# A change to a kernel

A Trainium2 kernel in raw Bass for eight cores. Each change is traced through the code before it is run; then its result is given, and at the end why.

## The inputs

From the reference program:

~~~python
D_MODEL = 1024
BATCH = 16
SEQ = 2048
DEPTH = 1
DEC_BATCH = 8
DEC_SEQ = 64
PAST_LEN = 4096
QBLK = 128
SB_HEADS = 8
SB_HEAD_DIM = 128
SB_WIDTH = SB_HEADS * SB_HEAD_DIM
POOL_WINDOWS = (2, 4, 8, 16)
POOL_GROUPS = len(POOL_WINDOWS)
POOL_WIDTH = D_MODEL
POOL_GROUP_DIM = POOL_WIDTH // POOL_GROUPS
POOL_BUF = max(POOL_WINDOWS) - 1
IN_COLS = 4 * SB_WIDTH + 2 * POOL_WIDTH + 2 * D_MODEL
EPS = 1e-6
def setup_inputs(seed: int = 0) -> dict:
    key = jax.random.key(seed)
    ks = jax.random.split(key, 13)
    f = jnp.float32
    nrm = lambda k, s, sc: jax.random.normal(k, s, f) * sc
    return {
        "x_prompt": nrm(ks[0], (BATCH, SEQ, D_MODEL), 1.0),
        "x_sample": nrm(ks[1], (DEC_BATCH, DEC_SEQ, D_MODEL), 1.0),
        "cache_k": nrm(ks[2], (DEPTH, DEC_BATCH, PAST_LEN, SB_HEADS, SB_HEAD_DIM), 1.0),
        "cache_v": nrm(ks[3], (DEPTH, DEC_BATCH, PAST_LEN, SB_HEADS, SB_HEAD_DIM), 1.0),
        "state_pool": nrm(ks[4], (DEPTH, DEC_BATCH, POOL_BUF, POOL_WIDTH), 1.0),
        "norm_g": 1.0 + nrm(ks[5], (DEPTH, D_MODEL), 0.05),
        "w_in": nrm(ks[6], (DEPTH, D_MODEL, IN_COLS), D_MODEL ** -0.5),
        "w_pool": nrm(ks[7], (DEPTH, POOL_GROUPS, POOL_GROUP_DIM, POOL_GROUP_DIM), POOL_GROUP_DIM ** -0.5),
        "pool_scale": 1.0 + nrm(ks[8], (DEPTH, POOL_WIDTH), 0.1),
        "w_br_a": nrm(ks[9], (DEPTH, SB_WIDTH, D_MODEL), SB_WIDTH ** -0.5),
        "w_br_b": nrm(ks[10], (DEPTH, POOL_WIDTH, D_MODEL), POOL_WIDTH ** -0.5),
        "w_out": nrm(ks[11], (DEPTH, D_MODEL, D_MODEL), D_MODEL ** -0.5),
        "final_g": 1.0 + nrm(ks[12], (D_MODEL,), 0.05),
    }
~~~

## The kernel

This version passes the check below. Parts that the changes do not touch are left out, as marked.

~~~python
import contextlib
from dataclasses import dataclass
import numpy as np
import concourse.bass as bass
import concourse.mybir as mybir
from concourse.bass_utils import run_bass_kernel_spmd
F32 = mybir.dt.float32
BF16 = mybir.dt.bfloat16
I32 = mybir.dt.int32
AF = mybir.ActivationFunctionType
ALU = mybir.AluOpType
D = 1024
KC = 8
NH = 8
POOLBUF = 15
SCALE = 128.0 ** -0.5
EPS = 1e-6
MASKV = -240.0
NXS = 11
NXL = 3
NO = 6
GS = 8
HALVES = [{0: [], 1: [0], 2: [1], 3: [2], 4: [3], 5: [4], 6: [5], 7: [6, 7]},
          {0: [0], 1: [1], 2: [2], 3: [3], 4: [4], 5: [5], 6: [], 7: [6, 7]}]
class Eng:
    def __init__(self, e):
        self.e = e
        self.had = {}
    def wait_ge(self, sem, value):
        if value > self.had.get(id(sem), 0):
            self.had[id(sem)] = value
            self.e.wait_ge(sem, value)
# ... lines 33 to 63 left out
def build_nc(NSEQ=2, T=2048, PAST=4096, DS=64):
    nc = bass.Bass("TRN2", target_bir_lowering=False)
    def IN(n, s):
        return nc.dram_tensor(n, s, F32, kind="ExternalInput").ap()
    def OUT(n, s):
        return nc.dram_tensor(n, s, F32, kind="ExternalOutput").ap()
# ... lines 70 to 90 left out
    TT = T // 128
    NPB = PAST // 128
    NCU = NPB // GS
    NQ = T // 512
    TX = T + DS
    LAST = NSEQ - 1
    offs = {"at": 16512}
    def alloc(name, shape, dt):
        nb = 2 if dt == BF16 else 4
        for d in shape[1:]:
            nb *= d
        at = (offs["at"] + 31) // 32 * 32
        offs["at"] = at + nb
        assert offs["at"] <= 229376, name
        return nc.alloc_sbuf_tensor_at(name, shape, dt, offset=at)
    ident_bf = alloc("ident_bf", [128, 128], BF16)
# ... lines 107 to 120 left out
    W = [alloc("W%d" % i, [128, KC, 4, 128], BF16) for i in range(3)]
    hT = alloc("hT", [128, KC, TX], BF16)
    GAT = alloc("GAT", [128, KC, TX], BF16)
    gb_at = (offs["at"] + 31) // 32 * 32
    GBT = alloc("GBT", [128, KC, TX], BF16)
# ... lines 126 to 128 left out
    kT = [alloc("kT0", [128, T], BF16)]
    vtok = [alloc("vtok0", [128, TT, 128], BF16)]
    kvst = [alloc("kvst%d" % i, [128, 2, 2, 128], F32) for i in range(2)]
    ktokb = alloc("ktokb", [128, 8, 128], BF16)
    part_b = offs["at"]
    U = alloc("U", [128, 2, 528], F32)
# ... lines 135 to 140 left out
    E = [alloc("E%d" % i, [128, 1024], F32) for i in range(2)]
# ... lines 142 to 148 left out
    kTc = [alloc("kTc%d" % i, [128, GS, 128], BF16) for i in range(NCU)]
    cst = [alloc("cst%d" % i, [128, GS, 128], BF16) for i in range(NCU)]
    offs["at"] = region
    wout = alloc("wout", [128, KC, D], BF16)
# ... lines 153 to 156 left out
    MT = alloc("MT", [128, KC, TX], BF16)
# ... lines 158 to 169 left out
    psZ = [nc.alloc_psum_tensor("psZ%d" % i, [128, 1024], F32) for i in range(2)]
    psO = nc.alloc_psum_tensor("psO", [128, 512], F32)
    psP = [nc.alloc_psum_tensor("psP%d" % i, [128, 512], F32) for i in range(3)]
    ps = [psZ[0][:, 0:512], psZ[0][:, 512:1024], psZ[1][:, 0:512], psZ[1][:, 512:1024], psO[:, :]] + [t[:, :] for t in psP]
    def pst(b):
        return ps[b].bitcast(BF16)
    def pst3(b):
        return pst(b).rearrange("p (k t) -> p k t", k=KC)
    w_in_v = w_in.rearrange("(kc p) c -> p kc c", p=128)
# ... lines 179 to 189 left out
    count = {}
    def tick(name):
        count[name] = count.get(name, 0) + 1
        return count[name] - 1
    def bank(b, signals=True):
        uses[b] += 1
        fills[b] += 1 if signals else 0
        return Use(b, uses[b] - 1, fills[b], b, uses[b] - 1)
    def z_bank(p, both):
        b = 2 * p
        uses[b] += 1
        fills[b] += 1
        if both:
            uses[b + 1] += 1
            return Use(b, uses[b] - 1, fills[b], b + 1, uses[b + 1] - 1)
        return Use(b, uses[b] - 1, fills[b], b, uses[b] - 1)
    def pj_bank():
        return bank(5 + tick("pj") % 3)
    def all_bank():
        return bank(tick("all") % 8)
    def add(kind, **kw):
        plan.append(Step(kind, **kw))
        return plan[-1]
    slot_units = [[], [], []]
    slot_next = [0, 0, 0]
    def new_unit(slot, src):
        q = slot_units[slot]
        u = Unit(slot, len(q), src, prev=q[-1] if q else None)
        q.append(u)
        return u
    PU, BU, MU = {}, {}, {}
# ... lines 221 to 228 left out
    def load_next(slot):
        if slot_next[slot] < len(slot_units[slot]):
            add("wload", u=slot_units[slot][slot_next[slot]])
            slot_next[slot] += 1
    stat_n = {"n": 0}
    def stat():
        stat_n["n"] += 1
        return (stat_n["n"] - 1) % 16
# ... lines 237 to 241 left out
    x_read = [(0, 0)] * (NXS + NXL)
    def plan_xin(s, tt, mt, w0=0):
        b = tick("xfirst") % NXS if s == 0 else NXS + tick("xlate") % NXL
        x_fill[b] += 1
        xin_q.append(add("xin", s=s, tt=tt, n=b, rows=128 if tt < TT else DS,
                         x=dict(fill=x_fill[b], mt=mt, sq=x_read[b][0], hn=x_read[b][1], w0=w0, pod=count.get("pout", 0))))
    def plan_stats(s, tt):
        xi = xin_q.pop(0)
        norm_q.append(add("nstat", s=s, tt=tt, rows=xi.rows, n=tick("norm"), j=stat(), x=dict(tr=tr_use, b=xi.n, fill=xi.x["fill"])))
        x_read[xi.n] = (0, count["norm"])
    def plan_square(k):
        xi = xin_q.pop(0)
        add("nsq", s=xi.s, tt=xi.tt, rows=xi.rows, n=tick("square"), j=k, x=dict(b=xi.n, fill=xi.x["fill"]))
        x_read[xi.n] = (count["square"], 0)
    def plan_norm(k):
        xi = xin_q.pop(0)
        norm_q.append(add("nmul", s=xi.s, tt=xi.tt, rows=xi.rows, n=tick("norm"), j=16 + k,
                          x=dict(tr=tr_use, b=xi.n, fill=xi.x["fill"], rs=count["factor"])))
        x_read[xi.n] = (0, count["norm"])
    def plan_turn(use=None):
        st = norm_q.pop(0)
        use = use or pj_bank()
        tr_use[st.n] = use
        tr_use["last"] = use
        add("ntr", s=st.s, tt=st.tt, rows=st.rows, n=st.n, use=use)
        add("norm_ev", s=st.s, tt=st.tt, rows=st.rows, use=use)
        hT_use[(st.s, st.tt)] = use
    ready = {}
    kvb_at = {}
    def group(kind, s, h, u, tc, t0, wd, key, last=False, j=0, **kw):
        hold = {}
        def first():
            hold["use"] = pj_bank()
            add(kind, s=s, h=h, u=u, tc=tc, t0=t0, wd=wd, half=0, j=j, use=hold["use"], x=dict(kw))
            if wd < 512:
                second()
        def second():
            add(kind, s=s, h=h, u=u, tc=tc, t0=t0, wd=wd, half=1, j=j, use=hold["use"], x=dict(kw))
            u.last = hold["use"]
            if last:
                load_next(u.slot)
        def evac():
            n = tick("kv") if kind == "skv" else 0
            add(kind + "_ev", s=s, h=h, tc=tc, t0=t0, wd=wd, j=j, n=n, use=hold["use"], x=dict(kw, kvb=kvb_at.get(n - 2, 0)))
            ready[key] = hold["use"]
        if wd < 512:
            return [("pe", 0.3, first), ("ev", 0.25, evac)]
        return [("pe", 0.87, first), ("pe", 0.87, second), ("ev", 0.7, evac)]
    def kv_group(s, h, u, t2, last):
        hold = {}
        def half(k):
            def f():
                if k == 0:
                    hold["use"] = pj_bank()
                add("kv", s=s, h=h, u=u, tt=2 * t2 + k, half=k, use=hold["use"])
                if k == 1:
                    u.last = hold["use"]
                    if last:
                        load_next(u.slot)
            return f
        def evac():
            n = tick("kv")
            add("kv_ev", s=s, h=h, tt=2 * t2, n=n, use=hold["use"], x=dict(kvb=kvb_at.get(n - 2, 0)))
            ready[("v", s, h, t2)] = kvb_at[n] = tick("kvb") + 1
        return [("pe", 0.87, half(0)), ("pe", 0.87, half(1)), ("ev", 0.7, evac)]
    def kt_group(s, h, g):
        hold = {}
        def tr():
            hold["use"] = pj_bank()
            add("kt", s=s, h=h, g=g, use=hold["use"], x=dict(src=ready[("v", s, h, 4 * g + 3)]))
        def evac():
            add("kt_ev", s=s, h=h, g=g, use=hold["use"])
            ready[("k", s, h, g)] = hold["use"]
        return [("pe!", 0.5, tr), ("ev", 0.7, evac)]
    def proj_groups(s, h):
        u = PU[(s, h)]
        out = []
        for tc in range(NQ):
            end = tc == NQ - 1 and s != LAST
            out.append(group("q", s, h, u, tc, 512 * tc, 512, ("q", s, h, tc)))
            out.append(kv_group(s, h, u, 2 * tc, False))
            out.append(kv_group(s, h, u, 2 * tc + 1, False))
            out.append(group("ga", s, h, u, tc, 512 * tc, 512, ("ga", s, h, tc), last=end))
            if tc % 2 == 1:
                out.append(kt_group(s, h, tc // 2))
        if s == LAST:
            out.append(group("q", s, h, u, NQ, T, DS, ("q", s, h, NQ)))
            out.append(group("sk", s, h, u, NQ, T, DS, ("sk", s, h)))
            out.append(group("ga", s, h, u, NQ, T, DS, ("ga", s, h, NQ)))
            out.append(group("skv", s, h, u, NQ, T, DS, ("skv", s, h), last=True))
        return out
    def b_chunks(s, half):
        cs = [(tc, 512 * tc, 512) for tc in range(NQ // 2 * (half % 2), NQ // 2 * (half % 2 + 1))]
        if s == LAST and half % 2 == 1:
            cs.append((NQ, T, DS))
        return cs
# ... lines 338 to 350 left out
                def pool(p=p, j=j, end=end):
                    x = dict(p, u=ready[("u", s, g, p["tc"], j)], lev=count.get("lev", 0), nfix=count.get("fix", 0),
                             zp_before=zp_of.get(p["n"] - 1), k=2 * p["n"] + j)
                    count["lev"] = x["lev"] + g + (1 if p["fix"] else 0)
                    if p["fix"]:
                        count["fix"] = x["nfix"] + 1
                    p["x%d" % j] = x
                    add("pool", s=s, g=g, j=j, x=x)
                    if end and j == 1:
                        load_next(u.slot)
                def pbf(p=p, j=j):
                    add("pbf", s=s, g=g, j=j, x=p["x%d" % j])
# ... lines 363 to 369 left out
                def zp(p=p, d=d, hold=hold):
                    hold["use"] = pj_bank()
                    zp_of[p["n"]] = hold["use"]
                    add("zp", s=s, g=g, j=d, use=hold["use"], x=p)
                def zpe(p=p, d=d, hold=hold):
                    add("zp_ev", s=s, g=g, j=d, use=hold["use"], x=dict(p, gb=gb_use[(s, 2 * g + d, p["tc"])]))
                    ready[("z", s)] = hold["use"]
# ... lines 377 to 386 left out
                def f(tc=tc, t0=t0, wd=wd, d=d):
                    use = pj_bank()
                    add("gb", s=s, u=u, j=d, g=g, t0=t0, wd=wd, use=use)
                    u.last = use
                    gb_use[(s, 2 * g + d, tc)] = use
# ... lines 392 to 394 left out
    def lump(s, h):
        x = dict(src=[ready[("ga", s, h, tc)] for tc in range(NQ + (1 if s == LAST else 0))])
        add("silu", s=s, h=h, wd=T + (DS if s == LAST else 0), x=x)
        silu_done[(s, h)] = tick("silu") + 1
        for half in HALVES[min(s, 1)][h]:
            for f in gate_groups(s, half):
                f()
    def head_pairs(s, h):
        out = []
        def unit(kb, a0, off, first, last):
            n = 512 - a0
            return dict(kb=kb, a0=a0, off=off, n=n, diag=kb >= 4 * c, dn=128, carry=not first, last=last, K=128, qn=n, groups=[kb])
# ... lines 407 to 415 left out
        if s == LAST:
            out.append(dict(kind="s", c=NQ, first=True, last=False, K=DS, n0=0, n1=DS,
                            units=[dict(kb=0, a0=0, off=0, n=DS, diag=True, dn=DS, carry=False, last=False, K=DS, qn=DS, groups=[0])]))
            for cu in range(0, NCU, 2):
                un = []
                for r in range(2):
                    grp = list(range(NPB - 1 - GS * (cu + r), NPB - 1 - GS * (cu + r + 1), -1))
                    un.append(dict(kb=0, a0=0, off=512 * r, n=512, diag=False, dn=0, carry=True, last=cu + r == NCU - 1, K=128,
                                   qn=DS, groups=grp, cu=cu + r))
                out.append(dict(kind="c", c=NQ, first=False, last=cu + 2 >= NCU, K=128, n0=0, n1=1024, units=un))
        for p in out:
            p.update(s=s, h=h)
# ... lines 428 to 433 left out
    def plan_attention(s):
        pairs = []
        for h in range(NH):
            pairs += head_pairs(s, h)
        S = len(pairs)
        p_base = count.get("pair", 0)
        first_of = {}
        for i, p in enumerate(pairs):
            first_of.setdefault(p["h"], i)
        chain = {}
        def a1(i):
            p = pairs[i]
            p["i"] = tick("pair")
            p["z"] = z_bank(p["i"] % 2, p["n1"] > 512)
            if p["first"]:
                chain["n"] = tick("chain")
                chain["u"] = 0
                add("zero", n=chain["n"], s=s, x=dict(hn=count["norm"], kind=p["kind"]))
            p["chain"] = chain["n"]
            for un in p["units"]:
                un["in"] = acc[p["chain"] % 2][chain["u"] % 3]
                un["out"] = acc[p["chain"] % 2][(chain["u"] + 1) % 3]
                chain["u"] += 1
            add("A1", x=p)
        def logw(i):
            p = pairs[i]
            for un in p["units"]:
                un["acc0"] = count.get("acc", 0)
                if not un["last"]:
                    count["acc"] = count.get("acc", 0) + 1
                if len(un["groups"]) > 1:
                    un["pre"] = tick("pre") + 1
            count["logw"] = count.get("logw", 0) + (2 if p["n1"] > 512 else 1)
            p["lw"] = pair_logw[p["i"]] = count["logw"]
            add("B", x=p)
            pair_acc[p["i"]] = count.get("acc", 0)
            if p["last"]:
                chain_end[p["chain"]] = (p["lw"], count.get("acc", 0))
        def av(i):
            p = pairs[i]
            if p["first"]:
                chain["o"] = bank(4, signals=False)
            p["o"] = chain["o"]
            add("C", x=p)
            if p["kind"] == "c" and p["last"]:
                cache_av[p["h"]] = p["i"] + 1
            if p["last"]:
                ready[("gat", s, p["c"])] = p["o"]
        def head_extras(h):
            gr = proj_groups(s, h + 1) if h + 1 < NH else []
            bg = [pool_groups(s, half) for half in HALVES[min(s, 1)][h]]
            flat = []
            for b in bg:
                flat += b
            out = []
            if not gr:
                return flat
            a = b = 0
            while a < len(gr) or b < len(flat):
                if b < len(flat) and b * max(len(gr) - 2, 1) <= a * len(flat):
                    out.append(flat[b])
                    b += 1
                elif a < len(gr):
                    out.append(gr[a])
                    a += 1
                else:
                    out.append(flat[b])
                    b += 1
            return out
        def cache_keys(h):
            for cu in range(NCU):
                add("cload", s=s, h=h, g=cu, j=0, x=dict(av=cache_av.get(h - 1), tr=tr_use["last"]))
        def cache_groups(s, h):
            out = []
            for cu in range(NCU):
                hold = {}
                def tr(cu=cu, hold=hold):
                    hold["use"] = pj_bank()
                    add("ct", s=s, h=h, g=cu, use=hold["use"])
                def evac(cu=cu, hold=hold):
                    add("ct_ev", s=s, h=h, g=cu, use=hold["use"])
                    ready[("kc", s, h, cu)] = hold["use"]
                    add("cload", s=s, h=h, g=cu, j=1, use=hold["use"])
                out.append([("pe", 0.5, tr), ("ev", 0.7, evac)])
            return out
        pe_q, ev_q = [], []
        state = {"spent": 0.0}
        def run_pe(target):
            while pe_q and state["spent"] < target - 0.2:
                eng, cost, f = pe_q.pop(0)
                if eng == "pe!":
                    while ev_q:
                        ev_q.pop(0)[2]()
                if eng != "ev" and eng != "bg":
                    f()
                    state["spent"] += cost
                else:
                    ev_q.append((eng, cost, f))
        def run_ev(budget):
            while pe_q and pe_q[0][0] in ("ev", "bg"):
                ev_q.append(pe_q.pop(0))
            while ev_q and budget > 0:
                eng, cost, f = ev_q.pop(0)
                f()
                budget -= cost
        def flush():
            while pe_q or ev_q:
                run_ev(1e9)
                if pe_q:
                    run_pe(state["spent"] + 0.3)
        def first_pool_weights():
            load_next(2)
            plan[-1].x = dict(hn=count["norm"], use=PU[(s, 0)].last)
            add("scales")
        lump(s, 0)
        window = {max(first_of[h] - 2, 0): h for h in range(NH)}
        start = 0
        total = 0.0
        a1(0)
        a1(1)
        add("E", x=pairs[0])
        add("SP", x=pairs[0])
        for i in range(S):
            h = pairs[i]["h"]
            if h == NH - 1 and i == first_of[h]:
                add("wout", s=s, x=dict(pair=p_base + i, kv=count["kv"]))
            if i in window:
                hw = window[i]
                ex = head_extras(hw)
                if s == LAST:
                    cg = cache_groups(s, hw)
                    for k, it in enumerate(cg):
                        ex.insert(min(len(ex), (6 + 3 * k) if hw < NH - 1 else 5 + 2 * k), it)
                    ex.insert(3 if hw < NH - 1 else 1, [("ev", 0.0, lambda hw=hw: cache_keys(hw))])
                if s == 0 and hw == 0:
                    ex.insert(5, [("bg", 0.0, first_pool_weights)])
                pe_q[:] = [pc for it in ex for pc in it]
                total = sum(pc[1] for pc in pe_q if pc[0] in ("pe", "pe!"))
                state["spent"] = 0.0
                start = i
                nh = (first_of[hw + 1] - 2 if hw + 1 < NH else S - 2) - start
            k = i - start
            if i + 1 < S:
# ... lines 577 to 581 left out
            if i + 1 < S:
                add("SP", x=pairs[i + 1])
            boundary = h + 1 < NH and i + 3 == first_of.get(h + 1, -1)
            if boundary:
                flush()
# ... lines 587 to 681 left out
    def run_pieces(pieces):
        for (eng, cost, f) in pieces:
            f()
    load_next(0)
    add("consts")
    for s in range(NSEQ):
# ... lines 688 to 699 left out
            def chunks_of(n):
                return len(prj) if n >= NQ else 4 * n + n // 2
# ... lines 702 to 723 left out
        else:
            add("seq", s=s, x=dict(out=last_out["u"]))
            for k, it in enumerate(prj):
                run_pieces(it)
                if k in (1, 2):
                    add("out_fin", x=late_outs[k - 1])
# ... lines 730 to 732 left out
        rest = plan_merge(s)
        late_outs = plan_out(s, s + 1 if s + 1 < NSEQ else None, *rest)
    totals = dict(count)
    st = contextlib.ExitStack()
    with st:
        def sem(name):
            return st.enter_context(nc.semaphore(name))
        full = [sem("bank%d_full" % b) for b in range(8)]
        free = [sem("bank%d_free" % b) for b in range(8)]
# ... lines 742 to 745 left out
        s_w = [sem("w%d_in" % i) for i in range(3)]
        s_uz = sem("uhist_zeroed")
        s_x = [sem("x%d_in" % i) for i in range(NXS + NXL)]
        s_square = sem("row_squares")
        s_factor = sem("row_factors")
        s_stat = sem("row_stats")
        s_hn = sem("hn_ready")
        s_spt = sem("spt_in")
        s_kvb = sem("kv_bf16")
        s_kv = [sem("kv%d_out" % i) for i in range(2)]
        s_c = [sem("cache%d_in" % i) for i in range(NCU)]
        s_silu = sem("silu_done")
        s_zero = sem("acc_zeroed")
        s_e = sem("exp_z")
        s_sp = sem("softplus")
        s_acc = sem("acc_added")
        s_tmp = sem("sums_added")
        s_pre = sem("sums_of_two")
        s_logw = sem("logw_ready")
# ... lines 765 to 779 left out
        def weights(w, u, cols):
            if u.slot == 0 and u.n == 0:
                for j in cols:
                    w.wait_ge(s_w0[j], 16)
            else:
                w.wait_ge(s_w[u.slot], 64 * (u.n if u.slot == 0 else u.n + 1))
        def y_stored(w, n):
            for i in range(NO):
                w.wait_ge(s_yo[i], 16 * ((n - i + NO - 1) // NO))
        def tensor(e):
            w = Eng(e)
            for p in plan:
# ... lines 792 to 811 left out
                elif p.kind in ("q", "ga", "sk", "u"):
                    col = {"q": 0, "sk": 1, "ga": 3, "u": p.j}[p.kind]
                    if p.half == 0:
                        t = hT_use[(p.s, min(4 * p.tc + 3, TT))]
                        weights(w, p.u, [col])
                        w.wait_ge(free[t.b], t.k + 1)
                        w.wait_ge(free[u.b], u.k)
                    for kc in range(4 * p.half, 4 * p.half + 4):
                        ins = e.matmul(ps[u.b][:, 0:p.wd], lhsT=W[p.u.slot][:, kc, col, :], rhs=hT[:, kc, p.t0:p.t0 + p.wd],
                                       start=kc == 0, stop=kc == KC - 1)
                    if p.half == 1:
                        ins.then_inc(full[u.b], 1)
                elif p.kind == "kv":
                    if p.half == 0:
                        weights(w, p.u, [1, 2])
                        w.wait_ge(free[u.b], u.k)
                    t = hT_use[(p.s, p.tt)]
                    w.wait_ge(free[t.b], t.k + 1)
                    for kc in range(KC):
                        ins = e.matmul(ps[u.b][:, 256 * p.half:256 * p.half + 256], lhsT=hT[:, kc, p.tt * 128:(p.tt + 1) * 128],
                                       rhs=W[p.u.slot][:, kc, 1:3, :].rearrange("p j c -> p (j c)"),
                                       start=kc == 0 and p.half == 0, stop=kc == KC - 1, skip_group_check=p.half == 1)
                    if p.half == 1:
                        ins.then_inc(full[u.b], 1)
                elif p.kind == "skv":
                    if p.half == 0:
                        w.wait_ge(free[u.b], u.k)
                    for kc in range(4 * p.half, 4 * p.half + 4):
                        ins = e.matmul(ps[u.b][0:DS, 0:256], lhsT=hT[:, kc, T:T + DS],
                                       rhs=W[p.u.slot][:, kc, 1:3, :].rearrange("p j c -> p (j c)"), start=kc == 0, stop=kc == KC - 1)
                    if p.half == 1:
                        ins.then_inc(full[u.b], 1)
                elif p.kind == "kt":
                    w.wait_ge(s_kvb, x["src"])
                    w.wait_ge(free[u.b], u.k)
                    for q in range(8):
                        ins = e.transpose(out=pst3(u.b)[:, q, :], in_=ktokb[:, q, :], identity=ident_bf[:])
                    ins.then_inc(full[u.b], 1)
                elif p.kind == "ct":
                    w.wait_ge(s_c[p.g], 16 * (2 * p.h + 1))
                    w.wait_ge(free[u.b], u.k)
                    for q in range(8):
                        ins = e.transpose(out=pst3(u.b)[:, q, :], in_=cst[p.g][:, q, :], identity=ident_bf[:])
                    ins.then_inc(full[u.b], 1)
                elif p.kind == "gb":
                    weights(w, p.u, [])
                    w.wait_ge(free[u.b], u.k)
                    for kc in range(KC):
                        ins = e.matmul(ps[u.b][:, 0:p.wd], lhsT=W[p.u.slot][:, kc, 2 + p.j, :], rhs=hT[:, kc, p.t0:p.t0 + p.wd],
                                       start=kc == 0, stop=kc == KC - 1)
                    ins.then_inc(full[u.b], 1)
                elif p.kind == "zp":
                    n = x["wd"]
# ... lines 865 to 871 left out
                elif p.kind == "A1":
                    z, K, s, h = x["z"], x["K"], x["s"], x["h"]
                    zt = psZ[z.b // 2]
                    u = ready[("q", s, h, x["c"])]
                    w.wait_ge(free[u.b], u.k + 1)
                    for un in x["units"]:
                        off, a0, qn = un["off"], un["a0"], un["qn"]
                        if off < 512:
                            w.wait_ge(free[z.b], z.k)
                        else:
                            w.wait_ge(free[z.b2], z.k2)
                        if x["kind"] == "p":
                            q = qT[h % 2][:, x["c"] * 512 + a0:(x["c"] + 1) * 512]
                        else:
                            q = qTs[h % 2][:, :]
                        for g, kb in enumerate(un["groups"]):
                            if x["kind"] == "p":
                                u = ready[("k", s, h, kb // 8)]
                                w.wait_ge(free[u.b], u.k + 1)
                                k_ap = kT[h % 2][:, kb * 128:(kb + 1) * 128]
                            elif x["kind"] == "s":
                                u = ready[("sk", s, h)]
                                w.wait_ge(free[u.b], u.k + 1)
                                k_ap = kTs[h % 2][:, :]
                            else:
                                u = ready[("kc", s, h, un["cu"])]
                                w.wait_ge(free[u.b], u.k + 1)
                                k_ap = kTc[un["cu"]][:, kb % 8, :]
                            fst = g == 0 and (off in (0, 512) or (off == 128 and x["n0"] == 128))
                            ins = e.matmul(zt[0:K, off + g * qn:off + (g + 1) * qn], lhsT=k_ap, rhs=q,
                                           start=fst, stop=True, skip_group_check=not fst)
                        if un["diag"]:
                            ins = e.matmul(zt[0:K, off:off + un["dn"]], lhsT=ident_bf[0:K, 0:K], rhs=maskneg[0:K, 0:un["dn"]],
                                           start=False, stop=True, skip_group_check=True)
                    ins.then_inc(full[z.b], 1)
                elif p.kind == "B":
# ... lines 908 to 910 left out
                    for c0 in range(0, x["n1"], 512):
                        w.wait_ge(s_sp, x["lw"] - (1 if c0 + 512 < x["n1"] else 0))
                        a, b = max(c0, x["n0"]), min(c0 + 512, x["n1"])
                        ins = e.matmul(zt[0:K, a:b], lhsT=negtri[0:K, 0:K], rhs=sp[0:K, a:b], start=False, stop=True,
                                       skip_group_check=True)
                        for un in x["units"]:
                            off, n, a0, qn, G = un["off"], un["n"], un["a0"], un["qn"], len(un["groups"])
                            if not c0 <= off < c0 + 512:
                                continue
                            if G > 1:
# ... lines 921 to 942 left out
                elif p.kind == "C":
# ... lines 944 to 947 left out
                    for un in x["units"]:
# ... lines 949 to 953 left out
                        for g, kb in enumerate(un["groups"]):
                            if x["kind"] == "p":
                                w.wait_ge(s_kvb, ready[("v", s, h, kb // 2)])
                                v_ap = vtok[h % 2][:, kb, :]
                            elif x["kind"] == "s":
# ... lines 959 to 961 left out
                            else:
                                w.wait_ge(s_c[un["cu"]], 16 * (2 * h + 2))
                                v_ap = cst[un["cu"]][:, kb % 8, :]
                            ins = e.matmul(ps[o.b][:, a0:a0 + qn], lhsT=v_ap, rhs=ATb[0:K, off + g * qn:off + (g + 1) * qn],
# ... lines 966 to 1088 left out
        def vector(e):
            w = Eng(e)
            ntmp = 0
            for p in plan:
                x, u = p.x, p.use
                if p.kind == "consts":
                    w.wait_ge(s_const, 1)
                    for g in range(4):
                        e.tensor_scalar(out=rc[:, g, :], in0=iotf[:], scalar1=float(2 ** (g + 1)), scalar2=None,
                                        op0=ALU.min).then_inc(s_constd, 1)
                    for g in range(4):
                        w.wait_ge(s_constd, g + 1)
# ... lines 1101 to 1124 left out
                elif p.kind == "norm_ev" and p.s > 0:
                    w.wait_ge(full[u.b], u.f)
                    e.tensor_copy(out=hT[:, :, p.tt * 128:p.tt * 128 + p.rows], in_=pst3(u.b)[:, :, 0:p.rows]).then_inc(free[u.b], 1)
                elif p.kind == "q_ev":
                    dst = qT[p.h % 2][:, p.t0:p.t0 + p.wd] if p.tc < NQ else qTs[p.h % 2][:, :]
                    w.wait_ge(full[u.b], u.f)
                    e.tensor_scalar(out=dst, in0=ps[u.b][:, 0:p.wd], scalar1=SCALE, scalar2=None, op0=ALU.mult).then_inc(free[u.b], 1)
                elif p.kind == "sk_ev":
                    w.wait_ge(full[u.b], u.f)
                    e.tensor_copy(out=kTs[p.h % 2][:, :], in_=ps[u.b][:, 0:DS]).then_inc(free[u.b], 1)
                elif p.kind == "ga_ev":
                    w.wait_ge(full[u.b], u.f)
                    e.tensor_copy(out=GAT[:, p.h, p.t0:p.t0 + p.wd], in_=ps[u.b][:, 0:p.wd]).then_inc(free[u.b], 1)
                elif p.kind == "kv_ev":
                    sl = p.n % 2
                    pv = ps[u.b].rearrange("p (t j c) -> p t j c", t=2, j=2)
                    w.wait_ge(s_kv[sl], 32 * (p.n // 2))
                    w.wait_ge(s_kvb, x["kvb"])
                    w.wait_ge(full[u.b], u.f)
                    e.tensor_copy(out=kvst[sl][:, :, :, :].rearrange("p j t c -> p t j c"), in_=pv).then_inc(free[u.b], 1)
                elif p.kind == "skv_ev":
                    sl = p.n % 2
                    w.wait_ge(s_kv[sl], 32 * (p.n // 2))
                    w.wait_ge(s_kvb, x["kvb"])
                    w.wait_ge(full[u.b], u.f)
                    e.tensor_copy(out=kvst[sl][0:DS, :, 0, :], in_=ps[u.b][0:DS, 0:256].rearrange("p (j c) -> p j c", j=2))
                    e.tensor_copy(out=vtoks[p.h % 2][0:DS, :], in_=ps[u.b][0:DS, 128:256]).then_inc(free[u.b], 1)
                elif p.kind == "kt_ev":
                    w.wait_ge(full[u.b], u.f)
                    e.tensor_copy(out=kT[p.h % 2][:, p.g * 1024:(p.g + 1) * 1024], in_=pst(u.b)).then_inc(free[u.b], 1)
                elif p.kind == "ct_ev":
                    w.wait_ge(full[u.b], u.f)
                    e.tensor_copy(out=kTc[p.g][:, :, :].rearrange("p g c -> p (g c)"), in_=pst(u.b)).then_inc(free[u.b], 1)
                elif p.kind == "u_ev":
                    w.wait_ge(s_pbf, 2 * x["p"]["n"] - 1 + p.j)
                    w.wait_ge(full[u.b], u.f)
                    e.tensor_copy(out=U[:, p.j, 16:16 + p.wd], in_=ps[u.b][:, 0:p.wd]).then_inc(free[u.b], 1)
                elif p.kind == "pbf":
                    g, n, k, j = x["g"], x["wd"], x["k"], p.j
                    f = POOLBUF if x["fix"] else 0
                    w.wait_ge(s_pool, k + 1)
                    if x["zp_before"] is not None:
                        w.wait_ge(full[x["zp_before"].b], x["zp_before"].f)
                    e.scalar_tensor_tensor(out=Pbf[:, j, f:n], in0=Sb[g % 2][:, 16 + f:16 + n], scalar=1.0 / 2 ** (g + 1),
# ... lines 1169 to 1176 left out
                elif p.kind == "B":
                    i, K = x["i"], x["K"]
                    sp = SPb[i % 2]
                    for un in x["units"]:
                        if un["last"] and len(un["groups"]) == 1:
                            continue
                        off, n, a0, qn, G = un["off"], un["n"], un["a0"], un["qn"], len(un["groups"])
                        if x["first"]:
                            w.wait_ge(s_zero, x["chain"] + 1)
                        w.wait_ge(s_sp, x["lw"] - (1 if off < 512 < x["n1"] else 0))
                        if G > 1:
                            I = un["in"]
# ... lines 1189 to 1244 left out
        def gpsimd(e):
            w = Eng(e)
            for p in plan:
                x = p.x
                if p.kind == "wload":
# ... lines 1250 to 1256 left out
                    for j, (src, c0) in enumerate(p.u.src):
                        e.dma_start(out=W[p.u.slot][:, :, j, :], in_=src[:, :, c0:c0 + 128]).then_inc(
                            s_w0[j] if p.u.slot == 0 and p.u.n == 0 else s_w[p.u.slot], 16)
                elif p.kind == "consts":
# ... lines 1261 to 1280 left out
                elif p.kind == "seq":
                    if x["out"] is not None:
                        w.wait_ge(full[x["out"].b], x["out"].f)
                    e.memset(Uhist[:], 0.0).then_inc(s_uz, 1)
# ... lines 1285 to 1292 left out
                        e.memset(a0[:, :].rearrange("p (k t) -> p k t", k=4)[:, 0:4:3, :], 0.0)
                        e.memset(a1[:, 256:384], 0.0)
                        e.memset(a2[:, 128:256], 0.0).then_inc(s_zero, 1)
                    else:
                        e.memset(a0[:, 0:DS], 0.0)
                        e.memset(a1[:, 0:DS], 0.0).then_inc(s_zero, 1)
                elif p.kind == "kv_ev":
                    sl = p.n % 2
                    w.wait_ge(free[p.use.b], p.use.k + 1)
                    e.tensor_copy(out=ktokb[:, p.tt % 8:p.tt % 8 + 2, :], in_=kvst[sl][:, 0, :, :])
                    e.tensor_copy(out=vtok[p.h % 2][:, p.tt:p.tt + 2, :], in_=kvst[sl][:, 1, :, :]).then_inc(s_kvb, 1)
                elif p.kind == "cload" and p.j == 0:
                    w.wait_ge(s_spt, 16)
                    w.wait_ge(full[x["tr"].b], x["tr"].f)
                    if p.h > 0:
                        w.wait_ge(s_av, x["av"])
                    e.dma_start(out=cst[p.g][:], in_=ckv[:, NPB - GS * (p.g + 1):NPB - GS * p.g, p.h, :]).then_inc(s_c[p.g], 16)
                elif p.kind == "cload":
                    w.wait_ge(full[p.use.b], p.use.f)
                    e.dma_start(out=cst[p.g][:], in_=cvv[:, NPB - GS * (p.g + 1):NPB - GS * p.g, p.h, :]).then_inc(s_c[p.g], 16)
                elif p.kind == "wout":
                    w.wait_ge(s_av, x["pair"])
                    for i in range(2):
                        w.wait_ge(s_kv[i], 32 * ((x["kv"] - i + 1) // 2))
                    for half in range(2):
                        e.dma_start(out=wout[:, :, half * 512:(half + 1) * 512],
                                    in_=wov[:, :, half * 512:(half + 1) * 512]).then_inc(s_wout, 16)
                elif p.kind == "pool":
                    g, n, k, j = x["g"], x["wd"], x["k"], p.j
                    L = 16 + n
                    w.wait_ge(free[x["u"].b], x["u"].k + 1)
                    w.wait_ge(s_uz, p.s + 1)
# ... lines 1325 to 1327 left out
                    w.wait_ge(s_pbf, k)
                    src, sh, lo, lev = U[:, j, :], 1, 1, x["lev"]
                    for lv in range(g + 1):
                        ins = e.tensor_tensor(out=Sb[lv % 2][:, lo:L], in0=src[:, lo:L], in1=src[:, lo - sh:L - sh], op=ALU.add)
                        src, sh, lo = Sb[lv % 2], 2 * sh, 2 * lo + 1
                        if lv < g or x["fix"]:
                            ins.then_inc(s_lev, 1)
# ... lines 1335 to 1338 left out
                    if x["fix"]:
                        w.wait_ge(s_constd, 8)
                        e.tensor_tensor(out=tfix[:, 0:POOLBUF], in0=src[:, 16:16 + POOLBUF], in1=rc[:, g, 0:POOLBUF],
                                        op=ALU.mult).then_inc(s_fix, 1)
                        w.wait_ge(s_fix, x["nfix"] + 1)
                        if x["zp_before"] is not None:
                            w.wait_ge(full[x["zp_before"].b], x["zp_before"].f)
                        e.tensor_tensor(out=Pbf[:, j, 0:POOLBUF], in0=tfix[:, 0:POOLBUF], in1=U[:, j, 16:16 + POOLBUF],
# ... lines 1347 to 1352 left out
        def sync(e):
            w = Eng(e)
            for p in plan:
# ... lines 1356 to 1364 left out
                elif p.kind == "xin":
# ... lines 1366 to 1368 left out
                    w.wait_ge(s_hn, x["hn"])
                    w.wait_ge(s_w0[1], x["w0"])
                    src = xs[:, :] if p.tt == TT else xp[p.s, p.tt * 128:(p.tt + 1) * 128, :]
                    e.dma_start(out=xt[p.n][0:p.rows, :], in_=src).then_inc(s_x[p.n], 16)
                elif p.kind == "kv_ev":
                    sl = p.n % 2
                    w.wait_ge(free[p.use.b], p.use.k + 1)
                    e.dma_start(out=kview[p.s][:, p.tt:p.tt + 2, p.h, :], in_=kvst[sl][:, 0, :, :]).then_inc(s_kv[sl], 16)
                    e.dma_start(out=vview[p.s][:, p.tt:p.tt + 2, p.h, :], in_=kvst[sl][:, 1, :, :]).then_inc(s_kv[sl], 16)
                elif p.kind == "skv_ev":
                    sl = p.n % 2
                    w.wait_ge(free[p.use.b], p.use.k + 1)
                    e.dma_start(out=k_s[:, p.h * 128:(p.h + 1) * 128], in_=kvst[sl][0:DS, 0, 0, :]).then_inc(s_kv[sl], 16)
                    e.dma_start(out=v_s[:, p.h * 128:(p.h + 1) * 128], in_=kvst[sl][0:DS, 1, 0, :]).then_inc(s_kv[sl], 16)
                elif p.kind == "fgload":
                    w.wait_ge(s_mt, p.n)
                    e.dma_start(out=fg_bc[:], in_=final_g.partition_broadcast(128)).then_inc(s_fg, 16)
                elif p.kind == "xload":
                    n = x["n"]
                    w.wait_ge(s_mt, x["mt"])
                    w.wait_ge(s_yo[n % NO], 16 * (n // NO))
                    e.dma_start(out=ob[n % NO][0:x["rows"], :], in_=x["src"]).then_inc(s_xo[n % NO], 16)
                elif p.kind == "out_fin":
                    n = x["n"]
# ... lines 1393 to 1397 left out
            for i in range(2):
                e.wait_ge(s_kv[i], 32 * ((totals["kv"] - i + 1) // 2))
            for i in range(NO):
                e.wait_ge(s_yo[i], 16 * ((totals["otile"] - i + NO - 1) // NO))
# ... lines 1402 to 1408 left out
_NC_CACHE = {}
def kernel(x_prompt, x_sample, cache_k, cache_v, state_pool, norm_g, w_in, w_pool, pool_scale, w_br_a, w_br_b, w_out, final_g):
# ... lines 1411 to 1414 left out
    DB, DS, _ = x_sample.shape
    PAST = cache_k.shape[2]
    NSEQ = B // n
# ... lines 1418 to 1433 left out
    R = res.results
# ... lines 1435 to 1446 left out
~~~

## The check

Each version is built for the chip and then run in the instruction-level simulator with its race detector on. The run must end, and the outputs must be finite and agree with the reference within bounds. A version can fail by a data race, a semaphore race, a deadlock, NaN or inf, wrong values, a read of memory that it has not written, or a refusal by the build. The simulator fills memory that was never written with NaN and refuses most reads of bytes that still belong to an earlier tile.

## Change 1, to the kernel above

~~~diff
--- before.py
+++ after.py
@@ -267,6 +267,8 @@
         add("norm_ev", s=st.s, tt=st.tt, rows=st.rows, use=use)
         hT_use[(st.s, st.tt)] = use
     ready = {}
+    kt_done = {"n": 0}
+    last_z = {}
     kvb_at = {}
     def group(kind, s, h, u, tc, t0, wd, key, last=False, j=0, **kw):
         hold = {}
@@ -301,18 +303,14 @@
             return f
         def evac():
             n = tick("kv")
-            add("kv_ev", s=s, h=h, tt=2 * t2, n=n, use=hold["use"], x=dict(kvb=kvb_at.get(n - 2, 0)))
+            add("kv_ev", s=s, h=h, tt=2 * t2, n=n, use=hold["use"], x=dict(kvb=kvb_at.get(n - 2, 0), kt=kt_done["n"]))
             ready[("v", s, h, t2)] = kvb_at[n] = tick("kvb") + 1
         return [("pe", 0.87, half(0)), ("pe", 0.87, half(1)), ("ev", 0.7, evac)]
     def kt_group(s, h, g):
-        hold = {}
         def tr():
-            hold["use"] = pj_bank()
-            add("kt", s=s, h=h, g=g, use=hold["use"], x=dict(src=ready[("v", s, h, 4 * g + 3)]))
-        def evac():
-            add("kt_ev", s=s, h=h, g=g, use=hold["use"])
-            ready[("k", s, h, g)] = hold["use"]
-        return [("pe!", 0.5, tr), ("ev", 0.7, evac)]
+            add("kt", s=s, h=h, g=g, n=tick("turned"), x=dict(src=ready[("v", s, h, 4 * g + 3)], z=last_z.get((s, h - 2))))
+            ready[("k", s, h, g)] = kt_done["n"] = count["turned"]
+        return [("bg", 0.0, tr)]
     def proj_groups(s, h):
         u = PU[(s, h)]
         out = []
@@ -445,6 +443,7 @@
             p = pairs[i]
             p["i"] = tick("pair")
             p["z"] = z_bank(p["i"] % 2, p["n1"] > 512)
+            last_z[(s, p["h"])] = p["z"]
             if p["first"]:
                 chain["n"] = tick("chain")
                 chain["u"] = 0
@@ -506,15 +505,11 @@
         def cache_groups(s, h):
             out = []
             for cu in range(NCU):
-                hold = {}
-                def tr(cu=cu, hold=hold):
-                    hold["use"] = pj_bank()
-                    add("ct", s=s, h=h, g=cu, use=hold["use"])
-                def evac(cu=cu, hold=hold):
-                    add("ct_ev", s=s, h=h, g=cu, use=hold["use"])
-                    ready[("kc", s, h, cu)] = hold["use"]
-                    add("cload", s=s, h=h, g=cu, j=1, use=hold["use"])
-                out.append([("pe", 0.5, tr), ("ev", 0.7, evac)])
+                def tr(cu=cu):
+                    add("ct", s=s, h=h, g=cu, x=dict(z=last_z.get((s, h - 1))))
+                    ready[("kc", s, h, cu)] = h + 1
+                    add("cload", s=s, h=h, g=cu, j=1, n=h + 1)
+                out.append([("bg", 0.0, tr)])
             return out
         pe_q, ev_q = [], []
         state = {"spent": 0.0}
@@ -556,14 +551,14 @@
         for i in range(S):
             h = pairs[i]["h"]
             if h == NH - 1 and i == first_of[h]:
-                add("wout", s=s, x=dict(pair=p_base + i, kv=count["kv"]))
+                add("wout", s=s, x=dict(pair=p_base + i, kv=count["kv"], kvb=count["kvb"]))
             if i in window:
                 hw = window[i]
                 ex = head_extras(hw)
                 if s == LAST:
                     cg = cache_groups(s, hw)
                     for k, it in enumerate(cg):
-                        ex.insert(min(len(ex), (6 + 3 * k) if hw < NH - 1 else 5 + 2 * k), it)
+                        ex.insert(min(len(ex), (9 + 3 * k) if hw < NH - 1 else 6 + 2 * k), it)
                     ex.insert(3 if hw < NH - 1 else 1, [("ev", 0.0, lambda hw=hw: cache_keys(hw))])
                 if s == 0 and hw == 0:
                     ex.insert(5, [("bg", 0.0, first_pool_weights)])
@@ -752,6 +747,8 @@
         s_hn = sem("hn_ready")
         s_spt = sem("spt_in")
         s_kvb = sem("kv_bf16")
+        s_turn = sem("keys_turned")
+        s_cturn = [sem("cache%d_turned" % i) for i in range(NCU)]
         s_kv = [sem("kv%d_out" % i) for i in range(2)]
         s_c = [sem("cache%d_in" % i) for i in range(NCU)]
         s_silu = sem("silu_done")
@@ -841,18 +838,6 @@
                                        rhs=W[p.u.slot][:, kc, 1:3, :].rearrange("p j c -> p (j c)"), start=kc == 0, stop=kc == KC - 1)
                     if p.half == 1:
                         ins.then_inc(full[u.b], 1)
-                elif p.kind == "kt":
-                    w.wait_ge(s_kvb, x["src"])
-                    w.wait_ge(free[u.b], u.k)
-                    for q in range(8):
-                        ins = e.transpose(out=pst3(u.b)[:, q, :], in_=ktokb[:, q, :], identity=ident_bf[:])
-                    ins.then_inc(full[u.b], 1)
-                elif p.kind == "ct":
-                    w.wait_ge(s_c[p.g], 16 * (2 * p.h + 1))
-                    w.wait_ge(free[u.b], u.k)
-                    for q in range(8):
-                        ins = e.transpose(out=pst3(u.b)[:, q, :], in_=cst[p.g][:, q, :], identity=ident_bf[:])
-                    ins.then_inc(full[u.b], 1)
                 elif p.kind == "gb":
                     weights(w, p.u, [])
                     w.wait_ge(free[u.b], u.k)
@@ -886,16 +871,14 @@
                             q = qTs[h % 2][:, :]
                         for g, kb in enumerate(un["groups"]):
                             if x["kind"] == "p":
-                                u = ready[("k", s, h, kb // 8)]
-                                w.wait_ge(free[u.b], u.k + 1)
+                                w.wait_ge(s_turn, 16 * ready[("k", s, h, kb // 8)])
                                 k_ap = kT[h % 2][:, kb * 128:(kb + 1) * 128]
                             elif x["kind"] == "s":
                                 u = ready[("sk", s, h)]
                                 w.wait_ge(free[u.b], u.k + 1)
                                 k_ap = kTs[h % 2][:, :]
                             else:
-                                u = ready[("kc", s, h, un["cu"])]
-                                w.wait_ge(free[u.b], u.k + 1)
+                                w.wait_ge(s_cturn[un["cu"]], 16 * ready[("kc", s, h, un["cu"])])
                                 k_ap = kTc[un["cu"]][:, kb % 8, :]
                             fst = g == 0 and (off in (0, 512) or (off == 128 and x["n0"] == 128))
                             ins = e.matmul(zt[0:K, off + g * qn:off + (g + 1) * qn], lhsT=k_ap, rhs=q,
@@ -1149,12 +1132,6 @@
                     w.wait_ge(full[u.b], u.f)
                     e.tensor_copy(out=kvst[sl][0:DS, :, 0, :], in_=ps[u.b][0:DS, 0:256].rearrange("p (j c) -> p j c", j=2))
                     e.tensor_copy(out=vtoks[p.h % 2][0:DS, :], in_=ps[u.b][0:DS, 128:256]).then_inc(free[u.b], 1)
-                elif p.kind == "kt_ev":
-                    w.wait_ge(full[u.b], u.f)
-                    e.tensor_copy(out=kT[p.h % 2][:, p.g * 1024:(p.g + 1) * 1024], in_=pst(u.b)).then_inc(free[u.b], 1)
-                elif p.kind == "ct_ev":
-                    w.wait_ge(full[u.b], u.f)
-                    e.tensor_copy(out=kTc[p.g][:, :, :].rearrange("p g c -> p (g c)"), in_=pst(u.b)).then_inc(free[u.b], 1)
                 elif p.kind == "u_ev":
                     w.wait_ge(s_pbf, 2 * x["p"]["n"] - 1 + p.j)
                     w.wait_ge(full[u.b], u.f)
@@ -1299,6 +1276,7 @@
                 elif p.kind == "kv_ev":
                     sl = p.n % 2
                     w.wait_ge(free[p.use.b], p.use.k + 1)
+                    w.wait_ge(s_turn, 16 * x["kt"])
                     e.tensor_copy(out=ktokb[:, p.tt % 8:p.tt % 8 + 2, :], in_=kvst[sl][:, 0, :, :])
                     e.tensor_copy(out=vtok[p.h % 2][:, p.tt:p.tt + 2, :], in_=kvst[sl][:, 1, :, :]).then_inc(s_kvb, 1)
                 elif p.kind == "cload" and p.j == 0:
@@ -1308,10 +1286,11 @@
                         w.wait_ge(s_av, x["av"])
                     e.dma_start(out=cst[p.g][:], in_=ckv[:, NPB - GS * (p.g + 1):NPB - GS * p.g, p.h, :]).then_inc(s_c[p.g], 16)
                 elif p.kind == "cload":
-                    w.wait_ge(full[p.use.b], p.use.f)
+                    w.wait_ge(s_cturn[p.g], 16 * p.n)
                     e.dma_start(out=cst[p.g][:], in_=cvv[:, NPB - GS * (p.g + 1):NPB - GS * p.g, p.h, :]).then_inc(s_c[p.g], 16)
                 elif p.kind == "wout":
                     w.wait_ge(s_av, x["pair"])
+                    w.wait_ge(s_kvb, x["kvb"])
                     for i in range(2):
                         w.wait_ge(s_kv[i], 32 * ((x["kv"] - i + 1) // 2))
                     for half in range(2):
@@ -1375,6 +1354,17 @@
                     w.wait_ge(free[p.use.b], p.use.k + 1)
                     e.dma_start(out=kview[p.s][:, p.tt:p.tt + 2, p.h, :], in_=kvst[sl][:, 0, :, :]).then_inc(s_kv[sl], 16)
                     e.dma_start(out=vview[p.s][:, p.tt:p.tt + 2, p.h, :], in_=kvst[sl][:, 1, :, :]).then_inc(s_kv[sl], 16)
+                elif p.kind == "kt":
+                    if x["z"] is not None:
+                        w.wait_ge(full[x["z"].b], x["z"].f)
+                    w.wait_ge(s_kvb, x["src"])
+                    e.dma_start_transpose(out=kT[p.h % 2][:, p.g * 1024:(p.g + 1) * 1024].rearrange("p (q t) -> p q t", q=8),
+                                          in_=ktokb[:, :, :].rearrange("p q d -> p (q d)")).then_inc(s_turn, 16)
+                elif p.kind == "ct":
+                    if x["z"] is not None:
+                        w.wait_ge(full[x["z"].b], x["z"].f)
+                    w.wait_ge(s_c[p.g], 16 * (2 * p.h + 1))
+                    e.dma_start_transpose(out=kTc[p.g][:, :, :], in_=cst[p.g][:, :, :].rearrange("p q d -> p (q d)")).then_inc(s_cturn[p.g], 16)
                 elif p.kind == "skv_ev":
                     sl = p.n % 2
                     w.wait_ge(free[p.use.b], p.use.k + 1)
~~~

### Trace

1. The diff in order.
 - `kt_done` and `last_z` are new planning dictionaries.
 - `kv_ev` gains `kt=kt_done["n"]`. `kt_group` loses its bank and evacuation and becomes one "bg" item.
 - `a1` records `last_z[(s, h)]`.
 - `cache_groups` loses its bank and evacuation; `ct` is "bg" and is inserted at 9+3k or 6+2k.
 - `wout` gains a wait on `s_kvb`.
 - Semaphores `s_turn` and four `s_cturn` are added.
 - The `kt`/`ct` code of the tensor and vector engines goes. A1 waits on `s_turn`/`s_cturn`.
 - The gpsimd `kv_ev` waits on `s_turn`, and the second `cload` on `s_cturn`.
 - Sync gains two `dma_start_transpose` branches, from `ktokb` to `kT` and from `cst` to `kTc`.

2. Operands of the new DMAs. `ktokb` is [128, 8, 128] BF16, viewed as [128, 1024]. The destination is 1024 columns of `kT[h%2]`, viewed as [128, 8, 128]. For `ct`, `cst` and `kTc` have the same shapes. The Trainium skill's DMA page asks for HWDGE, an SBUF destination, two-byte data, partitions in multiples of 16 and 32-byte alignment. `alloc` aligns to 32, and `p.g * 1024` elements is 2048 bytes. SP is an HWDGE engine, so all five points hold. Block q transposed puts key t of block q at column q*128+t, the layout that `kT[...][:, kb * 128:(kb + 1) * 128]` reads, if the three-dimensional destination is filled block by block. The Trainium skill does not say how the call orders blocks; the shapes admit that reading.

3. Plan order of `kt`. Both `run_pe` and `run_ev` move "ev" and "bg" items into the one FIFO `ev_q`, and `run_pieces` calls items in order. In `proj_groups`, tc 0 and 1 give kv groups t2 = 0..3, then kt g=0, then t2 = 4..7, then kt g=1. So `ready[("v", s, h, 4 * g + 3)]` exists at kt, and t2=4 sees the new `kt_done`. The removed "pe!" drain is not missed, because kt now follows the evacuations in the same queue.

4. Can `ktokb` be overwritten while kt reads it? First trip: kt g=0 of head 0 sets `kt_done` to 1. The gpsimd `kv_ev` for t2=4 runs `w.wait_ge(s_turn, 16 * x["kt"])`, i.e. 16, before it writes slots 0 and 1. Head 1's t2=0 waits for 32, and sequence 1's first waits for 16 times every earlier kt. The reuse is ordered.

5. One semaphore serves many DMAs, and the DMA page warns that two in flight can fill each other's count. For kt number 2 to issue, `s_kvb` must reach the value of t2=7. Gpsimd's t2=4..7 casts lie before that and waited for `s_turn` at 16, so kt number 1 has landed. The same chain holds between heads. Never are two kt in flight, so 16*n means n landed.

6. Are the writes of `kT[h%2]` ordered behind its old readers? Head h is projected in the window of head h-1, which opens at pair `first_of[h-1] - 2`. `a1(0)` and `a1(1)` precede the loop; the `a1` call inside it is in lines 587 to 681, left out. Independently, kt needs `s_kvb`, which needs `free` of a kv bank, which needs kv matmuls. Those follow head h-2's A1s in the tensor plan, unless a trailing A1 is planned later; there `full[x["z"].b]` adds the recorded A1. For sequence 1, heads 0 and 1 have z None, and the kv matmuls come after all of sequence 0's attention. The PSUM page says matmuls complete in program order, so the chain closes it.

7. `cst` and `kTc`. At head h, `cload` j=0 brings `s_c` to 16*(2h+1), ct waits for that, ct brings `s_cturn` to 16*(h+1), and `cload` j=1 waits for `16 * p.n` = 16*(h+1) before it overwrites `cst`. C waits for 16*(2h+2). Head 0: 16, 16, 32; head 3: 112, 64, 128; head 7: 240, 128, 256. One increment is in flight on each at a time. Old `kTc` readers are covered by `last_z` of head h-1, whose recorded pair should be its last cache pair. At head 0 z is None; the cload before ct follows gpsimd's `kv_ev` casts, which needed vector's own, so the earlier sequence's vector work is behind it.

8. Deadlock on sync. The kt waits name steps planned earlier: an A1, and a cast. The ct waits name a `cload` earlier in the same FIFO. The gpsimd waits name a kt or ct planned earlier. The open point is A1 on cache keys: if planned ahead of its ct, sync could be held by a `kv_ev` behind that A1. With NCU = 4, ct sits at 9, 12, 15 and 18. Head 6 has no pool half: 22 projection items plus 5, so the last ct comes at about 70 percent, while the cache pairs are the last two of the head. Head 7 keeps 6, 8, 10 and 12. The pacing target is left out, yet the margin is wide.

9. Two transposing streams corrupt each other, by the same DMA page. Both new calls are on sync, one stream. The scalar code is left out; no printed line transposes there.

10. `wout` overlays earlier buffers from `region`. Previously tensor's kt waited on `s_kvb` and C followed it, so `s_av` implied that gpsimd had finished with `kvst`. That implication is gone; `w.wait_ge(s_kvb, x["kvb"])` restores it. Is the DMA read of `ktokb` by head 7's second kt also needed? No `s_turn` wait stands at `wout`, and the early A1s of head 7 may need only g=0.

11. Does `wout` reach `ktokb`? `region` is in a left-out line. `wout` is 8*1024*2 = 16384 bytes. `kT0`, `vtok0` and two `kvst` are 4096 + 4096 + 4096 = 12288, and `ktokb` is 2048 more, 14336. `U` follows, and head 7 still runs pool halves 6 and 7 through it, so a `wout` starting at `kT0` would hit live `U`. It must start at least 2048 bytes earlier. An even `qT` buffer of 4096 before `kT0` would end `wout` exactly at the end of `kvst`, short of `ktokb`. The printed lines do not show an overlap; this stays open.

12. Removed bank traffic. Fewer `pj_bank` calls shift bank numbers, but each use carries its own counts from `bank`, and no removed `full` or `free` increment is still counted, since the uses are not made either.

13. Weighing. No printed line yields a certain fault. The riskiest new access is the asynchronous read of `ktokb`, closed for casts by `w.wait_ge(s_turn, 16 * x["kt"])`; the residue is the `wout` overlay, a possible data race. The forecast is that the version passes.

Verdict before the run: it passes the check (chance of passing: 69 in 100).

### Result

The version passed the check. It also gave the right result on a Trainium2 chip.

## Why change 1 passed

A near version failed with a semaphore race:

~~~text
SemaphoreRace: Pool (I-24418) waits for semaphore $147 keys_turned >= 304, which can be met by SP (I-25847) (incremented it to 304) and also by SP (I-25852) (incremented it to 320): on hardware the wait may pass after either.
~~~

From that version to this one:

~~~diff
--- before.py
+++ after.py
@@ -507,7 +507,7 @@
             for cu in range(NCU):
                 def tr(cu=cu):
-                    add("ct", s=s, h=h, g=cu, n=tick("turned"), x=dict(z=last_z.get((s, h - 1))))
-                    ready[("kc", s, h, cu)] = count["turned"]
-                    add("cload", s=s, h=h, g=cu, j=1, n=count["turned"])
+                    add("ct", s=s, h=h, g=cu, x=dict(z=last_z.get((s, h - 1))))
+                    ready[("kc", s, h, cu)] = h + 1
+                    add("cload", s=s, h=h, g=cu, j=1, n=h + 1)
                 out.append([("bg", 0.0, tr)])
             return out
@@ -749,4 +749,5 @@
         s_kvb = sem("kv_bf16")
         s_turn = sem("keys_turned")
+        s_cturn = [sem("cache%d_turned" % i) for i in range(NCU)]
         s_kv = [sem("kv%d_out" % i) for i in range(2)]
         s_c = [sem("cache%d_in" % i) for i in range(NCU)]
@@ -878,5 +879,5 @@
                                 k_ap = kTs[h % 2][:, :]
                             else:
-                                w.wait_ge(s_turn, 16 * ready[("kc", s, h, un["cu"])])
+                                w.wait_ge(s_cturn[un["cu"]], 16 * ready[("kc", s, h, un["cu"])])
                                 k_ap = kTc[un["cu"]][:, kb % 8, :]
                             fst = g == 0 and (off in (0, 512) or (off == 128 and x["n0"] == 128))
@@ -1286,5 +1287,5 @@
                     e.dma_start(out=cst[p.g][:], in_=ckv[:, NPB - GS * (p.g + 1):NPB - GS * p.g, p.h, :]).then_inc(s_c[p.g], 16)
                 elif p.kind == "cload":
-                    w.wait_ge(s_turn, 16 * p.n)
+                    w.wait_ge(s_cturn[p.g], 16 * p.n)
                     e.dma_start(out=cst[p.g][:], in_=cvv[:, NPB - GS * (p.g + 1):NPB - GS * p.g, p.h, :]).then_inc(s_c[p.g], 16)
                 elif p.kind == "wout":
@@ -1364,5 +1365,5 @@
                         w.wait_ge(full[x["z"].b], x["z"].f)
                     w.wait_ge(s_c[p.g], 16 * (2 * p.h + 1))
-                    e.dma_start_transpose(out=kTc[p.g][:, :, :], in_=cst[p.g][:, :, :].rearrange("p q d -> p (q d)")).then_inc(s_turn, 16)
+                    e.dma_start_transpose(out=kTc[p.g][:, :, :], in_=cst[p.g][:, :, :].rearrange("p q d -> p (q d)")).then_inc(s_cturn[p.g], 16)
                 elif p.kind == "skv_ev":
                     sl = p.n % 2
~~~

The change breaks most easily where asynchronous transposes share a completion count. The DMA page says each DMA adds 16 in separate increments, so with two in flight a wait that counts only one can pass on the other's share.

In the near version both `kt` and `ct` incremented `s_turn`. The message shows it: Pool's wait for 304 (turn 19) can be met by the SP increment to 304 or by the one to 320. Likely these are head 0's first and second cache transposes and the wait is the second `cload`: `ct` waits only on its own `s_c[p.g]` and, after head 0, on `full`, so nothing held the second back until the first had landed.

Here `ct` ends in `.then_inc(s_cturn[p.g], 16)`. On one cache slot the next head's transpose needs `w.wait_ge(s_c[p.g], 16 * (2 * p.h + 1))`, and that key load follows, on Pool, the earlier `w.wait_ge(s_cturn[p.g], 16 * p.n)`. So one increment is outstanding.

On `s_turn` only `kt` remains. Each later `kt` needs a cast through `s_kvb`, and that cast sits behind `w.wait_ge(s_turn, 16 * x["kt"])`. The rule comes from the DMA page and the message.

The trace in hindsight. Steps 5 and 7 decided it: one transpose in flight on `s_turn`, one on each `s_cturn`, which is what the near version lacked. A false wording is in step 8, "Head 7 keeps 6, 8, 10 and 12"; the diff moves it there from `5 + 2 * k`, that is 5, 7, 9 and 11. The recounted 22 items, 27 in all, 14336 bytes and the semaphore values hold. Step 2's block order, step 8's deadlock doubt and step 11's `wout` overlay over `ktokb` are settled for this run: values, progress and the race detector were clean, and the chip's result was right. Steps 6, 7 (head 0), 8, 9 and 11 rested partly on left-out lines, and step 11's `qT` placement was a guess.

To carry over. When engine transposes become DMA transposes, check for every semaphore wait that each increment it did not count is held until that wait has passed or until the transfers it counted have fully landed; transfers with no such chain need separate semaphores, unless every wait counts them together.
